# A change to a kernel

A Trainium2 kernel in raw Bass. Each change is traced through the code before it is run; then its result is given, and at the end why.

## The inputs

From the reference program:

~~~python
D_MODEL = 1024
BATCH = 1
SEQ = 512
DEPTH = 2
N_HEADS_A = 8
HEAD_DIM_A = 64
WIDTH_A = N_HEADS_A * HEAD_DIM_A
DILATED_PATTERNS = ((128, 1), (512, 4), (2048, 16))
N_POOL_GROUPS = 4
POOL_WINDOWS = (2, 4, 8, 16)
WIDTH_B = D_MODEL // 2
POOL_GROUP_DIM = WIDTH_B // N_POOL_GROUPS
MIX_WIDTH_EVEN = WIDTH_A + WIDTH_B
IN_WIDTH_EVEN = 3 * WIDTH_A + WIDTH_B
REL_BUCKETS = 32
REL_MAX_DISTANCE = 2048
N_HEADS_C = 4
INNER_C = 2 * D_MODEL
HEAD_DIM_C = INNER_C // N_HEADS_C
CONV_WIDTH = 4
QKV_BLOCK = 4
MLSTM_CHUNK = 64
D_FF = 256 * ((8 * D_MODEL // 3 + 255) // 256)
FFN_RESIDUAL = 0.5
RMS_EPS = 1e-6
N_EVEN = (DEPTH + 1) // 2
N_ODD = DEPTH // 2
kernel_name = 'hybrid_dilated_pool_mlstm_macaron'
~~~

The reference program's inputs, by name, type and shape:

~~~text
x: float32 [1, 512, 1024]
rel_bias: float32 [32, 8]
norm_gains: float32 [2, 3, 1024]
ffn_w_gate: float32 [2, 2, 1024, 2816]
ffn_w_up: float32 [2, 2, 1024, 2816]
ffn_w_down: float32 [2, 2, 2816, 1024]
ev_w_in: float32 [1, 1024, 2048]
ev_q_gain: float32 [1, 64]
ev_k_gain: float32 [1, 64]
ev_pool_w: float32 [1, 4, 128, 128]
ev_pool_scale: float32 [1, 512]
ev_w_out: float32 [1, 1024, 1024]
od_w_in: float32 [1, 1024, 4096]
od_conv_w: float32 [1, 4, 2048]
od_conv_b: float32 [1, 2048]
od_wq: float32 [1, 512, 4, 4]
od_wk: float32 [1, 512, 4, 4]
od_wv: float32 [1, 512, 4, 4]
od_w_gates: float32 [1, 6144, 8]
od_b_gates: float32 [1, 8]
od_skip: float32 [1, 2048]
od_out_gain: float32 [1, 2048]
od_w_out: float32 [1, 2048, 1024]
~~~

## The kernel

This version passes the check below. Parts that the changes do not touch are left out, as marked.

~~~python
import math
from contextlib import ExitStack
import numpy as np
import concourse.bass as bass
from concourse import mybir
F32 = mybir.dt.float32
F32R = mybir.dt.float32r
ACT = mybir.ActivationFunctionType
ALU = mybir.AluOpType
LOG_EXP = "natural_log_exp_and_others"
P = 128
T = 512
# ... lines 13 to 17 left out
SLOTS = 4
KMAX = 8
# ... lines 20 to 103 left out
def trunk(nc, xT, par_d, cst_d, hot_d, relb_d, w3_d, wgr_d, poolw_d, pick_d, gu_d, down_d, down2_d, ein_d, eout_d,
          oin_d, oout_d, skew_d, out_d):
    ctx = ExitStack()
    with ctx:
# ... lines 108 to 136 left out
        SB = KMAX * P * 4
        RING = at("RING", [P, 2 * SLOTS * KMAX * P], ring0, 0)
        RAW = [RING[:, 2 * s * KMAX * P:(2 * s + 1) * KMAX * P] for s in range(SLOTS)]
        LO = [at(f"LO{s}", [P, KMAX * P], ring0, 2 * s * SB, F32R) for s in range(SLOTS)]
        HI = [at(f"HI{s}", [P, KMAX * P], ring0, (2 * s + 1) * SB, F32R) for s in range(SLOTS)]
# ... lines 142 to 213 left out
        half_in = [sem(f"half_in{j}") for j in range(2)]
        high_made, low_made = sem("high_made"), sem("low_made")
        par_in, cst_in, hot_in, skew_out, skew_in, prep_in, out_done = (
            sem(n) for n in ("par_in", "cst_in", "hot_in", "skew_out", "skew_in", "prep_in", "out_done"))
        weights_in = [sem(f"weights_in{s}") for s in range(SLOTS)]
        hi_ready, lo_ready, unit_done = sem("hi_ready"), sem("lo_ready"), sem("unit_done")
# ... lines 220 to 241 left out
        a_rows, m_rows, rows_out, max_in, floor_in, sel_ready, a_turned, acol_ready = (
            sem(n) for n in ("a_rows", "m_rows", "rows_out", "max_in", "floor_in", "sel_ready", "a_turned",
# ... lines 244 to 268 left out
        PARTS = TT - 1
        OUT_BANKS = (6, 7, 5, 4)
        BIAS_PARTS = ((0, T), (T, BW))
        N_EIN, N_EOUT = 4 * Q_EIN, 4 * Q_EOUT
        N_V, N_POOL, N_ATTN = N_EIN + 12, N_EOUT, N_EOUT + 4
        STEPS = [(hp, i) for hp in range(HA // 2) for i in range(TT)]
        NS = len(STEPS)
        V_STEP = {2 * m - 2 + c: (m, c) for m in (1, 2, 3) for c in range(2)}
        TURN_V = {0: 0, 2: 1, 4: 2, 6: 3}
        POOL_AT = {1 + g: g for g in range(NG)}
        MIX_AT = {(6 + m if m < 7 else 14): m for m in range(8)}
        SPLIT_AT = {(1 + 2 * n if n < 7 else NS): N_POOL + n for n in range(8)}
        ATTN_AT = {4 * hp + 5: hp for hp in range(HA // 2 - 1)}
        ATTN_BANK = (5, 4, 0, 1, 2, 3, 6, 7)
        SPREAD_BANK = (4, 5, 6, 7, 5, 4, 6, 7)
        def mix_bank(m):
            return 5 - m % 2
        def read_out(eng, item):
            r = ITEM[item]
            eng.wait_ge(item_read[r % 3], r // 3 + 1)
        keys_d = nc.dram_tensor("keys_dram", (HC - 1, P, HT_, 2, T), F32R, kind="Internal").ap()
        ROW = CT * P
        STEP = 4 * ROW + 4
        blocks_d = nc.dram_tensor("blocks_dram", (3, 3 * ROW + P // 4 * STEP), F32R, kind="Internal").ap()
        zeros_out, diagonals_out, values_in = moved[4], moved[5], moved[6]
        def blocks(t, n):
            return blocks_d[t:t + n, 0:P * ROW].rearrange("t (p c z) -> p t c z", c=CT, z=P)
# ... lines 296 to 302 stand in the diff
            return skew_d[h, n, 0:T].unsqueeze(0).to_broadcast([P, T])
        def read_through(eng, item):
            for r in range(ITEM[item] - 2, ITEM[item] + 1):
                eng.wait_ge(item_read[r % 3], r // 3 + 1)
        def block_banks(p):
            return 2 * (p % 2), 2 * (p % 2) + 1
        def plain_bank(f, n):
            return n + 1 if f < 2 and 4 <= n < 7 else n % 4
        def block_count(f, p):
            return sum(FT - PLAIN[i] for i in range(f)) + p - PLAIN[f]
        def pair_count(f, p):
            same = [(i, n) for i in range(f + 1) for n in range(PLAIN[i], FT) if n % 2 == p % 2]
            return same.index((f, p)) + 1
        def early_count(f, p):
            return EARLY * f + early_index(f, p)
        def early_index(f, p):
            return p - PLAIN[f] - (p > ALONE[f])
        def has_early(f, p):
            return p != ALONE[f] and 0 <= early_index(f, p) < EARLY
        def leads(f, p):
            return has_early(f, p) and (p == PLAIN[f] or not has_early(f, p - 1))
        def early_pairs(f):
            return [p for p in range(FT) if has_early(f, p)]
        def early_tiles(f, p):
            c, first = early_index(f, p) // 4, FT - LATE[f] - 12
            return range(first) if c == 0 else range(first + 4 * c - 4, first + 4 * c)
        def early_pieces(f, p):
# ... lines 330 to 341 left out
        def _(sp):
            def load(q, j, src):
                sp.wait_ge(unit_done, 4 * q + j - 3)
                sp.dma_start(RAW[j][:, 0:src.shape[1]], src).then_inc(weights_in[j], 16)
            def load_half(q, j, src, first):
                sp.wait_ge(unit_done, 4 * q + j - 3)
                sp.dma_start(RAW[j][:].rearrange("p (m c) -> p m c", m=2),
                             src[:, :, first:first + 4 * P].rearrange("m p c -> p m c")).then_inc(weights_in[j], 16)
            def load_pair(f, p):
                b = p % 2
                sp.dma_start(ASR[:, b, 0, :], gu_d[f, 2 * p + 1, :, 0:4 * P]).then_inc(pair_in[b], 16)
                sp.dma_start(ASR[:, b, 1, :], gu_d[f, 2 * p, :, 4 * P:8 * P]).then_inc(pair_in[b], 16)
# ... lines 354 to 358 left out
            def block_ffn(f, q0, after):
# ... lines 360 to 374 left out
                for n in range(SLOTS, NU):
# ... lines 376 to 379 left out
                    load(q0 + n // 4, n % 4, gu_d[f, u])
# ... lines 381 to 389 left out
                    elif n % 2 and p == ALONE[f]:
                        load_early(p + 1)
                    elif n % 2 and has_early(f, p) and not leads(f, p):
                        load_early(p)
                for m in range(KX):
# ... lines 395 to 397 left out
                    if extra:
                        sp.dma_start(RAW[n % 4][:, 0:P], down_d[f, 8 + tile, :, 7 * P:8 * P]).then_inc(late_in[n % 4], 16)
                    sp.dma_start(RAW[n % 4][:, extra * P:LATE[f] * P], down2_d[f, tile]).then_inc(weights_in[n % 4], 16)
                if f == 0:
                    sp.wait_ge(early_done, EARLY)
                    for side in range(2):
                        rows = slice(P // 2 * side, P // 2 * side + P // 2)
# ... lines 405 to 413 left out
                                     keys[:, n, :].unsqueeze(1).to_broadcast([P // 4, 4, 4 * CT])
                                     ).then_inc(prep_in, 16)
                for j in range(SLOTS if after is not None else 0):
                    load(q0 + NU // 4 + 2, j, after[j])
                    if f == 1 and j == 0:
                        first_pairs(2)
            def projection(q0, n, src, after):
                sp.wait_ge(bank_free, 4 * q0 + 4)
                for c in range(HT_):
                    sp.dma_start(out_d[:, 2 * c:2 * c + 2, :], X[:, 2 * c:2 * c + 2, :]).then_inc(moved[c], 16)
                for i in range(1, n):
                    for j in range(SLOTS):
                        load(q0 + i, j, src[i * 4 + j])
                    if i == 3:
                        sp.wait_ge(prep_ready, 3)
                        for t in range(3):
                            for r in range(4):
                                sp.dma_start(diagonals(t, r).bitcast(F32), W3[r::4, t]).then_inc(diagonals_out, 16)
                core_rows(q0 + n)
                for j in range(SLOTS):
                    if j == 3:
                        sp.wait_ge(num_done, 5 * HC)
                    load(q0 + n, j, after[j])
            def value_blocks(h):
                if h == 0:
                    sp.wait_ge(diagonals_out, 16 + 16 * 12)
                sp.dma_start((BD if h % 2 else BD0)[:], blocks(2, 1)[:, 0, HT_ * h:HT_ * h + HT_, :].bitcast(F32)
                             ).then_inc(values_in, 16)
            def core_rows(q):
                value_blocks(0)
                sp.wait_ge(rows_out, 16)
                for h in range(HC):
                    if h + 1 < HC:
                        sp.wait_ge(item_done, ITEM[(h - 1, "v", HT_ - 1) if h else (0, "q", 0)] + 1)
                        value_blocks(h + 1)
                    if h:
                        sp.wait_ge(wt_exp, TT * h)
                    sp.dma_start(TMP[:, 6, :], head_rows(h, 0)).then_inc(max_in, 16)
                    if h == HC - 1:
                        sp.wait_ge(item_done, ITEM[(h - 1, "s", TT - 1)] + 1)
                        for c in range(HT_):
                            sp.dma_start(X[:, 2 * c:2 * c + 2, :],
                                         out_d[:, 2 * c:2 * c + 2, :]).then_inc(moved[c], 16)
                    if h:
                        sp.wait_ge(den_ready, h)
                    sp.dma_start(TMP[:, 7, :], head_rows(h, 1)).then_inc(floor_in, 16)
                sp.wait_ge(item_done, ITEM[(HC - 1, "s", TT - 1)] + 1)
            def x_tile(m):
# ... lines 462 to 474 stand in the diff
            start_half(1, 1)
            for j in range(2, SLOTS):
                sp.dma_start(RAW[j][:], gu_d[0, j]).then_inc(weights_in[j], 16)
            sp.dma_start(CST[:], cst_d).then_inc(cst_in, 16)
            sp.dma_start(W3[:], w3_d).then_inc(prep_in, 16)
            first_pairs(0)
            block_ffn(0, Q_FFN[0], ein_d)
            for n in range(4, 8):
                load(Q_EIN + n // 4, n % 4, ein_d[n])
            sp.wait_ge(bias_staged, 2)
            rows = P // HA
            sp.dma_start(skew_d.rearrange("h (r s) z -> (h r) s z", r=rows),
                         STG[:].unsqueeze(1).to_broadcast([P, P // rows, BW])).then_inc(skew_out, 16)
            for n in range(8, 16):
                load(Q_EIN + n // 4, n % 4, ein_d[8 + (n - 4) % 8])
                if n == 10:
                    sp.wait_ge(skew_out, 16)
                for h in range(2 * n - 20, 2 * n - 18) if 10 <= n < 14 else ():
                    flat = skew_d[h].rearrange("p z -> (p z)")
                    skewed = flat[P - 1:P - 1 + P * (BW - 1)].rearrange("(p z) -> p z", z=BW - 1)[:, 0:T]
                    sp.dma_start(G[:, h, :], skewed).then_inc(skew_in, 16)
            for n in range(8):
                load_half(Q_EOUT + n // 4, n % 4, eout_d[2 * (n % 4):2 * (n % 4) + 2], 0 if n >= 4 else 4 * P)
            sp.wait_ge(pv_done, 2 * NS)
            first_pairs(1)
            for j in range(SLOTS):
                load(Q_EOUT + 2, j, gu_d[1, j])
            block_ffn(1, Q_FFN[1], gu_d[2])
            block_ffn(2, Q_FFN[2], oin_d)
            projection(Q_OIN, 8, oin_d, [oout_d[PAIRED[j]] for j in range(SLOTS)])
            for n in range(4, 16):
                load(Q_OOUT + n // 4, n % 4, oout_d[n // 8 * 8 + PAIRED[n % 8]])
            for j in range(SLOTS):
                load(Q_OOUT + 4, j, gu_d[3, j])
            sp.wait_ge(unit_done, 4 * Q_FFN[3])
            first_pairs(3)
            block_ffn(3, Q_FFN[3], None)
            for m in range(KX):
                sp.wait_ge(bank_free, 4 * Q_END - 8 + m + 5)
                sp.dma_start(out_d[:, PAIRED[m], :], X[:, PAIRED[m], :]).then_inc(out_done, 16)
            sp.wait_ge(out_done, 16 * KX)
        @block.tensor
        def _(pe):
            def unit(q, j, kt, hi, lo, order=None, ready=None, bank=None):
                bank = j if bank is None else bank
                pe.wait_ge(lo_ready, 4 * q + j + 1)
                pe.wait_ge(bank_free, 4 * q + j + 1)
                products(j, bank, order or list(range(kt)), 0, kt, hi, lo, ready)
            def products(j, bank, order, n0, n1, hi, lo, ready=None):
                for n in range(n0, n1):
                    k = order[n]
                    if ready:
                        ready(k)
                    c = slice(k * P, k * P + P)
                    pe.matmul(PS[bank][:], HI[j][:, c], hi(k), start=(n == 0), stop=False)
                    pe.matmul(PS[bank][:], HI[j][:, c], lo(k), start=False, stop=False)
                    last = pe.matmul(PS[bank][:], LO[j][:, c], hi(k), start=False, stop=(n == len(order) - 1))
                if n1 == len(order):
                    last.then_inc(unit_done, 1)
            def xh(k):
                return XH[:, k, :]
            def xl(k):
                return XL[:, k, :]
            def x_tile_ready(r):
                return lambda k: pe.wait_ge(xl_ready, 8 * r + x_order(r).index(k) + 1)
            def start_of_stage(q, r):
                for n0, n1 in ((0, KX - 1), (KX - 1, KX)):
                    for j in range(2):
                        pe.wait_ge(lo_ready, 4 * q + j + 1)
                        pe.wait_ge(bank_free, 4 * q + j + 1)
                        products(j, j, x_order(r), n0, n1, xh, xl, x_tile_ready(r) if j == 0 else None)
                if r == 2:
                    unit(q, 2, KX, xh, xl)
                unit_with_norm(q, r, 3 if r == 2 else 2)
            def start_of_program():
                pe.wait_ge(mem_clear, 1)
                for n in range(WARM):
                    pe.matmul(PS[7][:], HH[:, 0, 0:P], HH[:, 0, :], start=True, stop=True)
                for n0, n1 in ((0, 2), (2, 4), (4, KX)):
# ... lines 554 to 561 stand in the diff
                unit_with_norm(0, 0, 3)
            def unit_with_norm(q, r, j=2):
                pe.wait_ge(lo_ready, 4 * q + j + 1)
                pe.wait_ge(bank_free, 4 * q + j + 1)
                products(j, j, list(range(KX)), 0, 3, xh, xl)
                norm(r)
                products(j, j, list(range(KX)), 3, KX, xh, xl)
            def norm(r):
                one = SELR[:, HC:HC + 1].to_broadcast([P, P])
                if r == 0:
                    pe.wait_ge(sel_ready, 1)
                pe.wait_ge(sq_lo, r + 1)
                pe.matmul(AUX[:], one, SQH[:], start=True, stop=False)
                pe.matmul(AUX[:], one, SQL[:], start=False, stop=True).then_inc(norm_sum, 1)
            def bias_rows():
                pe.wait_ge(bias_ready, 3)
                pe.wait_ge(std_ready, 2)
                for n, (z0, z1) in enumerate(BIAS_PARTS):
                    pe.matmul(PS[4 + n][:, 0:z1 - z0], RB[:], HOTR[:, z0:z1], start=True,
                              stop=True).then_inc(bias_sum, 1)
            def block_ffn(f, q0, r):
                base = 4 * q0
                def product(out, w_hi, w_lo, tokens, fresh=True, shares=False):
                    for k in range(4):
                        c = slice(k * P, k * P + P)
                        both = tokens(k)
                        pe.matmul(out, w_hi[:, c], both[:, 0, :], start=(fresh and k == 0), stop=False,
# ... lines 589 to 593 left out
                def chained(bank, w_hi, w_lo, tokens, fresh):
                    parts = bank.rearrange("p (m t) -> p m t", m=2)
                    for k in range(4):
                        c = slice(k * P, k * P + P)
                        pe.matmul(parts, w_hi[:, c], tokens(k), start=(fresh and k == 0), stop=False,
                                  skip_group_check=True)
                    for k in range(4):
                        c = slice(k * P, k * P + P)
# ... lines 602 to 604 left out
                def plain(tile, half):
                    t = slice(TH_ * half, TH_ * half + TH_)
# ... lines 607 to 611 left out
                def block(p):
# ... lines 613 to 616 left out
                    left, right = slice(0, 4 * P), slice(4 * P, 8 * P)
                    low, high = slice(0, TH_), slice(TH_, T)
                    pe.wait_ge(lo_ready, n + 1)
# ... lines 620 to 625 left out
                    chained(chain, HI[up][:, left], LO[up][:, left], plain(0, 0), True).then_inc(one_done, 1)
# ... lines 627 to 632 left out
                    product(up_bank[:, low], HI[up][:, right], LO[up][:, right], plain(4, 0),
# ... lines 634 to 637 left out
                    pe.wait_ge(lo_ready, n + 2)
                    product(gate_bank[:, low], HI[gate][:, right], LO[gate][:, right], form(3)).then_inc(unit_done, 1)
                def early(p):
# ... lines 641 to 645 left out
                    for half in range(2):
                        if e:
                            pe.wait_ge(early_free, 2 * e - 1 + half)
                        for k, h in enumerate(tiles):
                            col = slice((4 * half + k) * P, (4 * half + k) * P + P)
# ... lines 651 to 660 left out
                def down(m):
                    n = base + NU + m
                    pe.wait_ge(lo_ready, n + 1)
# ... lines 664 to 668 left out
                for n in range(3 if f > 1 else 4, 2 * PLAIN[f]):
                    if f < 2:
                        pe.wait_ge(lo_ready, base + n + 1)
# ... lines 672 to 681 left out
                for n0, n1 in ((0, kt - 1), (kt - 1, kt)):
                    for m in range(ahead):
                        down(m)
                        if n0:
                            pe.wait_ge(hl_ready, 22 * f + 22)
                        elif m == 0:
                            pe.wait_ge(hl_ready, 22 * f + 21)
                        products(m, m, list(range(kt)), n0, n1, hh, hl)
# ... lines 690 to 692 left out
            def even_mixer():
# ... lines 694 to 707 left out
                def spread(n, part):
                    m, bank = SPREAD[n], SPREAD_BANK[n]
                    group = slice(32 * (n % 4), 32 * (n % 4) + 32)
# ... lines 711 to 731 left out
                def scores(st):
# ... lines 733 to 736 left out
                    for half in range(2):
                        h = slice(EA * half, EA * half + EA)
# ... lines 739 to 742 left out
                def value_chunk(m, c):
                    if c == 0:
                        pe.wait_ge(lo_ready, N_V + m + 1)
# ... lines 746 to 767 left out
                def half_product(n, m, bank, k0, k1, first):
                    slot, col = n % SLOTS, m % 2 * 4 * P
                    for k in range(k0, k1):
                        c = slice(col + k * P, col + k * P + P)
                        pe.matmul(PS[bank][:], HI[slot][:, c], HH[:, first + k, :], start=(k == 0), stop=False)
                        pe.matmul(PS[bank][:], HI[slot][:, c], HL[:, first + k, :], start=False, stop=False)
                        last = pe.matmul(PS[bank][:], LO[slot][:, c], HH[:, first + k, :], start=False, stop=(k == 3))
                    if k1 == 4:
                        last.then_inc(unit_done if m % 2 else half_done, 1)
                def pooled_chunk(m):
                    n = N_POOL + m // 2
                    pe.wait_ge(lo_ready, n + 1)
# ... lines 780 to 782 left out
                    elif m == 1:
                        pe.wait_ge(v_ready, 4)
                    elif m % 2 == 0:
# ... lines 786 to 789 left out
                def attended_chunk(m, k0, k1):
                    n = N_ATTN + m // 2
                    if k0 == 0:
                        pe.wait_ge(lo_ready, n + 1)
# ... lines 794 to 796 left out
                        elif m == 1:
                            pe.wait_ge(bank_free, N_POOL + 3 + 5)
                        elif m < 4:
                            pe.wait_ge(s_shift, 2 * NS - 1 + m - 2)
                        elif m < 6:
# ... lines 802 to 859 left out
            def odd_mixer():
# ... lines 861 to 895 left out
                def query(h, c):
# ... lines 897 to 900 left out
                    else:
                        pe.wait_ge(low_made, START + CT - HT_ + c + 1)
# ... lines 903 to 911 left out
                def score(h, j):
                    if j == 0:
                        read_through(pe, (h, "q", HT_ - 1))
                    ps, tile = bank((h, "s", j)), slice(j * P, j * P + P)
# ... lines 916 to 927 left out
                for h in range(HC):
                    pe.wait_ge(blocks_in, 16 * (h + 1))
                    pe.wait_ge(values_in, 16 + 16 * (h + 1))
                    for name, c in head_order(h):
                        if name == "q":
                            query(h, c)
                        elif name == "v":
                            value(h, c)
                        elif name == "sum":
# ... lines 937 to 942 left out
                    for c in range(HT_):
                        if h:
                            pe.wait_ge(num_read, HT_ * (h - 1) + c + 1)
                        for j in range(PARTS):
                            pth, ptl = PTH[:, PO[j]:PO[j + 1]], PTL[:, PO[j]:PO[j + 1]]
                            keys = slice(j * P, j * P + P)
# ... lines 949 to 989 left out
        def _(act):
# ... lines 991 to 995 left out
            def split_hi(q, j, kt):
                act.wait_ge(weights_in[j], 16 * (q + 1))
                act.activation(HI[j][:, 0:kt * P], RAW[j][:, 0:kt * P], ACT.Copy).then_inc(hi_ready, 1)
            def split_unit(n):
                split_hi(n // SLOTS, n % SLOTS, 8)
            def gain_tile(r, n):
                m = x_order(r)[n]
                act.activation(XH[:, m, :], X[:, m, :], ACT.Copy, scale=par(C_NORM + 8 * r + m)).then_inc(xh_ready, 1)
# ... lines 1004 to 1008 left out
            def squares_high(r):
                act.wait_ge(sq_ready, 8 * r + 8)
                act.activation(SQH[:], SQ[:], ACT.Copy).then_inc(sq_hi, 1)
# ... lines 1012 to 1025 left out
            def form_inputs(f, a):
# ... lines 1027 to 1029 left out
                act.activation(MID[:, 0, :], X[:, a, TH_:T], ACT.Copy, scale=par(gain + a))
                act.activation(MID[:, 2:4, :], X[:, 4 + a, :].rearrange("p (h t) -> p h t", h=2), ACT.Copy,
                               scale=par(gain + 4 + a)).then_inc(form_in, 1)
            def form_split(f, a):
                act.wait_ge(form_made, 4 * f + a + 1)
                act.activation(BF[:, a, :, :], BFR[:, a, :, :], ACT.Copy).then_inc(form_hi, 1)
# ... lines 1036 to 1042 left out
            def block_ffn(f, q0, r, after):
                base = 4 * q0
                def split(n, cols):
                    j = n % SLOTS
                    act.wait_ge(weights_in[j], 16 * ((base + n) // 4 + 1))
                    if LATE[f] == 7 and NU <= n < NU + KX:
                        act.wait_ge(late_in[j], 16 * (2 * (f - 1) + (n - NU) // SLOTS + 1))
                    act.activation(HI[j][:, cols], RAW[j][:, cols], ACT.Copy).then_inc(hi_ready, 1)
                def sums_split(p, i):
# ... lines 1052 to 1056 left out
                    act.activation(ASH[:, p % 2, 2 * i:2 * i + 2, :], ASR[:, p % 2, 2 * i:2 * i + 2, :],
                                   ACT.Copy).then_inc(sum_hi, 1)
# ... lines 1059 to 1061 left out
                def h_high(p):
# ... lines 1063 to 1065 left out
                    act.activation(HH[:, p % 8, :], SG[:, p % 2, :], ACT.Copy).then_inc(hh_ready, 1)
                def early_split(p):
                    n = len(early_tiles(f, p))
                    act.wait_ge(early_in, 16 * early_loads(f, p))
                    act.activation(two_halves(DHI, n), two_halves(DRAW, n), ACT.Copy).then_inc(early_hi, 1)
                def halves(ap):
                    return ap.rearrange("p (h t) -> p h t", h=2)
                def copy_one(p):
# ... lines 1074 to 1077 left out
                    act.activation(MIDS[:, :, 0, :], halves(PS[4 + p % 2]), ACT.Copy).then_inc(one_copied, 1)
                def copy_five(p):
                    up_bank, gate_bank = block_banks(p)
                    act.wait_ge(five_done, block_count(f, p) + 1)
                    act.activation(PS[gate_bank][:, TH_:T], PS[up_bank][:, TH_:T], ACT.Copy).then_inc(five_copied, 1)
                def copy_six(p):
                    act.wait_ge(six_done, block_count(f, p) + 1)
                    act.activation(MIDS[:, :, 1, :], halves(PS[4 + p % 2]), ACT.Copy).then_inc(six_copied, 1)
                def copy_seven(p):
# ... lines 1087 to 1090 left out
                    act.activation(MID[:, 4, :], PS[4 + p % 2][:, TH_:T], ACT.Copy).then_inc(seven_copied, 1)
                whole, right = slice(0, KMAX * P), slice(4 * P, KMAX * P)
                now, first, late = GAIN_OF[f], PLAIN[f], slice(0, LATE[f] * P)
# ... lines 1094 to 1120 left out
                elif f == 1:
# ... lines 1122 to 1192 left out
                for m in range(KX):
# ... lines 1194 to 1197 left out
                    elif after:
# ... lines 1199 to 1201 left out
            def even_mixer():
                act.wait_ge(hot_in, 64)
                act.activation(HOTR[:], HOT[:], ACT.Copy).then_inc(bias_ready, 1)
                act.activation(RB[:].rearrange("p (h r) -> p h r", h=HA),
                               RELB[:].unsqueeze(2).to_broadcast([P, HA, P // HA]), ACT.Copy).then_inc(bias_ready, 1)
                def staged(n):
                    z0, z1 = BIAS_PARTS[n]
                    act.wait_ge(bias_sum, n + 1)
                    act.activation(STG[:, z0:z1], PS[4 + n][:, 0:z1 - z0], ACT.Copy).then_inc(bias_staged, 1)
                def window_mean(g):
                    mean = WSUM[:, g % 2, PAD:]
                    act.wait_ge(window_sum, g + 1)
                    act.activation(mean, mean, ACT.Copy, scale=1.0 / WINDOWS[g]).then_inc(mean_ready, 1)
                for n in range(12):
# ... lines 1216 to 1223 left out
                    if n == 7:
                        act.wait_ge(prep_in, 48)
                        act.activation(PICKR[:], PICK[:], ACT.Copy).then_inc(pick_ready, 1)
                    if n == 8:
# ... lines 1228 to 1231 left out
                        act.activation(ROWH[:], TMP[:, 4, :], ACT.Copy).then_inc(row_hi, 1)
# ... lines 1233 to 1242 left out
                def turned(st):
                    _, i = STEPS[st]
                    n = (i + 1) * P
                    for half in range(2):
# ... lines 1247 to 1250 left out
                        act.activation(TMP[:, 4 + 2 * (st % 2) + half, 0:n], PS[2 + half][:, 0:n],
                                       ACT.Copy).then_inc(pt_ready, 1)
                def attended(hp):
                    act.wait_ge(pv_done, 8 * hp + 8)
                    act.activation(HH[:, hp, :], PS[6 + hp % 2][:], ACT.Copy).then_inc(attn_hi, 1)
                for st in range(NS + 1):
# ... lines 1257 to 1264 left out
                    if st in TURN_V:
                        m = TURN_V[st]
                        act.wait_ge(v_turned, m + 1)
                        act.activation(V[:, 0:4, m * P:m * P + P], PS[4][:].rearrange("p (j f) -> p j f", j=TT),
                                       ACT.Copy).then_inc(v_ready, 1)
                    if st in POOL_AT:
                        g = POOL_AT[st]
                        act.wait_ge(pool_mm, g + 1)
                        act.activation(HH[:, 4 + g, :], PS[7][:], ACT.Copy, scale=par(C_PSC + g)).then_inc(pool_hi, 1)
# ... lines 1274 to 1284 left out
            def odd_mixer():
# ... lines 1286 to 1288 left out
                def gates():
                    act.wait_ge(gate_sum, CT // 4)
                    act.wait_ge(mem_clear, 3)
                    for g in range(4):
                        rows = slice(32 * g, 32 * g + 2 * HC)
# ... lines 1294 to 1302 left out
                def keys_high_part(i):
                    n = (i + HT_) % CT
                    if i < CT:
                        act.wait_ge(xc_ready, n + 1)
                        act.wait_ge(moved[n % HT_], X_OUT + 16 * (i // HT_))
                        act.activation(KEYS[0][:, n % HT_, 0, :], XC[:, n, :], ACT.Copy).then_inc(high_made, 1)
                def keys_out(i):
                    if 1 <= i <= CT - HT_:
                        act.wait_ge(low_made, START + i)
                        act.dma_start(keys_d[(i - 1) // HT_, :, (i - 1) % HT_].bitcast(F32), KEYS[0][:, (i - 1) % HT_].bitcast(F32)).then_inc(moved[(i - 1) % HT_], 16)
                def query_high_part(h, c):
                    r = ITEM[(h, "q", c)]
                    act.wait_ge(item_done, r + 1)
                    act.activation(QH[:, c, :], PS[5 + r % 3][:], ACT.Copy).then_inc(high_made, 1)
                for lq in range(8):
                    for j in range(SLOTS):
# ... lines 1319 to 1339 left out
                        if c == CT + 10:
# ... lines 1341 to 1343 left out
                            act.dma_start(skew_d[0:HC, 0:2, 0:T], TMP[0:HC, 2:4, :]).then_inc(rows_out, 16)
                def y_high(h, c):
                    if h >= 0:
                        act.wait_ge(y_ready, HT_ * h + c + 1)
                        act.activation(YH[:, HT_ * h + c, :], XC[:, HT_ * h + c, :], ACT.Copy).then_inc(yh_ready, 1)
# ... lines 1349 to 1353 left out
                def square_numerator(h, c):
                    if h >= 0:
# ... lines 1356 to 1358 left out
                        elif h and c < 3:
# ... lines 1360 to 1365 left out
                def value_high(h, c):
                    r = ITEM[(h, "v", c)]
                    act.wait_ge(item_done, r + 1)
                    act.activation(VH[:, HT_ * h + c, 0:T - P], PS[5 + r % 3][:, 0:T - P], ACT.Copy).then_inc(vh_ready, 1)
                    act.activation(VLAST[:, c, :], PS[5 + r % 3][:, T - P:], ACT.Copy).then_inc(vh_ready, 1)
                def sum_high_part(h):
                    act.wait_ge(key_sum, (TT - 1) * (h + 1))
                    act.activation(SUMH[:], WT[0], ACT.Copy).then_inc(sum_high, 1)
                def weight(h, j):
# ... lines 1375 to 1378 left out
                    elif h:
# ... lines 1380 to 1382 left out
                def product_high(h, j):
                    read_out(act, (h, "s", j))
                    act.activation(PTH[:, PO[j]:PO[j + 1]], WT[j], ACT.Copy).then_inc(pth_ready, 1)
# ... lines 1386 to 1412 left out
                    y_high(h - 2, 2)
                    y_high(h - 2, 3)
                    if h == HC - 1:
                        split_hi(Q_OOUT, 0, 8)
                        split_hi(Q_OOUT, 1, 8)
                    sum_high_part(h)
                    for c in range(3):
                        square_numerator(h, c)
                square_numerator(HC - 1, 3)
                denominator(HC - 1)
                split_hi(Q_OOUT, 2, 8)
                split_hi(Q_OOUT, 3, 8)
                root(HC - 1)
                for lq in range(4):
                    for j in range(SLOTS):
                        residual_tile(Q_OOUT + lq, j, 5 if lq >= 2 else None, 4 * (lq % 2) + j)
                        split_hi(Q_OOUT + lq + 1, j, 8)
                        if lq >= 2:
                            forms_behind(3, 4 * (lq % 2) + j)
                        if lq == 0:
                            y_high(HC - 2, j)
                        elif lq == 1 and j < 2:
                            y_high(HC - 1, 2 * j)
                            y_high(HC - 1, 2 * j + 1)
            act.dma_start(PAR[:], par_d).then_inc(par_in, 16)
            act.wait_ge(small_ready, 1)
            act.activation(ATT[:, 0, 0:1], EPST[:], ACT.Copy)
# ... lines 1440 to 1455 stand in the diff
            start_half(1, 1)
            for m in range(KX):
                if m in (2, 6):
                    split_hi(0, 2 if m == 2 else 3, 8)
                square_tile(0, m)
            act.wait_ge(cst_in, 16)
            act.activation(SELR[:], CST[:, K_ROW:K_ROW + HC + 1], ACT.Copy).then_inc(sel_ready, 1)
            block_ffn(0, Q_FFN[0], 1, True)
            squares_high(1)
            norm(1)
            even_mixer()
            block_ffn(1, Q_FFN[1], 3, True)
            block_ffn(2, Q_FFN[2], 4, True)
            squares_high(4)
            norm(4)
            odd_mixer()
            block_ffn(3, Q_FFN[3], None, False)
        @block.vector
        def _(dve):
            steps = [0]
            def link(ins):
                steps[0] += 1
                ins.then_inc(vector_step, 1)
                dve.wait_ge(vector_step, steps[0])
            def split_lo(q, j, kt):
                dve.wait_ge(hi_ready, 4 * q + j + 1)
                dve.tensor_tensor(LO[j][:, 0:kt * P], RAW[j][:, 0:kt * P], HI[j][:, 0:kt * P].bitcast(F32),
                                  ALU.subtract).then_inc(lo_ready, 1)
            def split_unit(n):
                split_lo(n // SLOTS, n % SLOTS, 8)
            def new_x_tile(r, n):
                m = x_order(r)[n]
                dve.wait_ge(xh_ready, 8 * r + n + 1)
                dve.scalar_tensor_tensor(XL[:, m, :], X[:, m, :], par(C_NORM + 8 * r + m), XH[:, m, :].bitcast(F32),
                                         ALU.mult, ALU.subtract).then_inc(xl_ready, 1)
# ... lines 1491 to 1497 left out
            def squares_low(r):
                dve.wait_ge(sq_hi, r + 1)
                dve.tensor_tensor(SQL[:], SQ[:], SQH[:].bitcast(F32), ALU.subtract).then_inc(sq_lo, 1)
# ... lines 1501 to 1510 left out
            def form(f, a):
                gain, done = C_NORM + 8 * GAIN_OF[f], 4 * f + a
                dve.wait_ge(form_in, done + 1)
                dve.scalar_tensor_tensor(BFR[:, a, 0, :], X[:, a, 0:TH_], par(gain + a), MID[:, 0, :], ALU.mult,
                                         ALU.subtract).then_inc(form_step, 1)
                dve.tensor_tensor(BFR[:, a, 1, :], MID[:, 3, :], MID[:, 0, :], ALU.subtract)
                dve.wait_ge(form_step, 2 * done + 1)
                dve.scalar_tensor_tensor(BFR[:, a, 2, :], BFR[:, a, 0, :], -1.0, MID[:, 3, :], ALU.mult,
                                         ALU.subtract).then_inc(form_step, 1)
                dve.wait_ge(form_step, 2 * done + 2)
                dve.scalar_tensor_tensor(BFR[:, a, 3, :], BFR[:, a, 2, :], -1.0, MID[:, 2, :], ALU.mult,
                                         ALU.subtract).then_inc(form_made, 1)
            def form_split(f, a):
                dve.wait_ge(form_hi, 4 * f + a + 1)
                dve.tensor_tensor(BFL[:, a, :, :], BFR[:, a, :, :], BF[:, a, :, :].bitcast(F32),
                                  ALU.subtract).then_inc(form_lo, 1)
# ... lines 1527 to 1533 left out
            def block_ffn(f, q0, r, after):
                base = 4 * q0
                def split(n, cols):
                    j = n % SLOTS
                    dve.wait_ge(hi_ready, base + n + 1)
                    dve.tensor_tensor(LO[j][:, cols], RAW[j][:, cols], HI[j][:, cols].bitcast(F32),
                                      ALU.subtract).then_inc(lo_ready, 1)
                def sums_second(p):
                    b, q = p % 2, (base + 2 * p) // 4
                    dve.wait_ge(weights_in[2 * b], 16 * (q + 1))
                    dve.wait_ge(pair_sum[b], 16 * pair_count(f, p))
                    dve.tensor_tensor(ASR[:, b, 2, :], ASR[:, b, 1, :], RAW[2 * b][:, 0:4 * P],
                                      ALU.add).then_inc(sum_made, 1)
                def sums_third(p):
                    b, g = p % 2, block_count(f, p)
                    dve.wait_ge(sum_made, 2 * g + 1)
                    dve.tensor_tensor(ASR[:, b, 3, :], ASR[:, b, 2, :], RAW[2 * b][:, 4 * P:8 * P],
                                      ALU.add).then_inc(sum_made, 1)
                def sums_split(p, i):
                    g = block_count(f, p)
                    dve.wait_ge(sum_hi, 2 * g + 1 + i)
                    dve.tensor_tensor(ASL[:, p % 2, 2 * i:2 * i + 2, :], ASR[:, p % 2, 2 * i:2 * i + 2, :],
                                      ASH[:, p % 2, 2 * i:2 * i + 2, :].bitcast(F32), ALU.subtract).then_inc(sum_lo, 1)
# ... lines 1557 to 1595 left out
                def early_split(p):
                    dve.wait_ge(early_hi, early_count(f, p) + 1)
                    n = len(early_tiles(f, p))
                    dve.tensor_tensor(two_halves(DLO, n), two_halves(DRAW, n), two_halves(DHI, n).bitcast(F32),
                                      ALU.subtract).then_inc(early_lo, 1)
# ... lines 1601 to 1605 left out
                whole, right = slice(0, KMAX * P), slice(4 * P, KMAX * P)
                now, first, late = GAIN_OF[f], PLAIN[f], slice(0, LATE[f] * P)
# ... lines 1608 to 1634 left out
                elif f == 1:
# ... lines 1636 to 1682 left out
                for p in range(first, FT):
# ... lines 1684 to 1703 left out
                    elif nxt:
# ... lines 1705 to 1726 left out
                def split_behind(m):
                    if m < 4:
                        split(NU + 4 + m, late)
                    elif after:
                        split(NU + 4 + m, whole)
                for m in range(KX):
# ... lines 1733 to 1735 left out
                    if after:
                        new_x_tile(r, m)
                    if f == 1 and m == KX - 2:
                        split_behind(m)
                    elif f == 1:
# ... lines 1741 to 1746 left out
            def even_mixer():
# ... lines 1748 to 1759 left out
                dve.tensor_tensor(low, RELB[P // 2:, :].unsqueeze(2).to_broadcast([P // 2, HA, P // HA]),
                                  low.bitcast(F32), ALU.subtract).then_inc(bias_ready, 1)
                for n in range(12):
# ... lines 1763 to 1767 left out
                    if n == 8:
                        dve.wait_ge(row_hi, 1)
                        dve.tensor_tensor(ROWL[:], TMP[:, 4, :], ROWH[:].bitcast(F32), ALU.subtract).then_inc(row_lo, 1)
# ... lines 1771 to 1800 left out
                def attended(hp):
                    dve.wait_ge(attn_hi, hp + 1)
                    dve.tensor_tensor(HL[:, hp, :], PS[6 + hp % 2][:], HH[:, hp, :].bitcast(F32),
                                      ALU.subtract).then_inc(attn_lo, 1)
                dve.wait_ge(skew_in, 16 * HA)
                for st in range(NS):
# ... lines 1807 to 1813 left out
                    if st - 1 in POOL_AT:
                        g = POOL_AT[st - 1]
                        dve.wait_ge(pool_hi, g + 1)
                        dve.scalar_tensor_tensor(HL[:, 4 + g, :], PS[7][:], par(C_PSC + g),
                                                 HH[:, 4 + g, :].bitcast(F32), ALU.mult,
                                                 ALU.subtract).then_inc(pool_lo, 1)
# ... lines 1820 to 1825 left out
                for m in range(9):
# ... lines 1827 to 1833 left out
                    if m:
                        new_x_tile(2, m - 1)
                        if m == 2:
                            dve.wait_ge(lo_ready, N_ATTN + 4)
                            split_unit(N_ATTN + 4)
                        elif m == 4:
# ... lines 1840 to 1842 left out
            def odd_mixer():
# ... lines 1844 to 1851 left out
                def keys_low_part(i):
                    n = (i + HT_) % CT
                    dve.wait_ge(high_made, START + i + 1)
                    keys = KEYS[0][:, n % HT_]
                    dve.tensor_tensor(keys[:, 1, :], XC[:, n, :], keys[:, 0, :].bitcast(F32),
                                      ALU.subtract).then_inc(low_made, 1)
                def gate_rows_m():
# ... lines 1859 to 1862 left out
                    link(dve.tensor_tensor(la, la, fg, ALU.subtract))
                    link(dve.tensor_tensor_scan(fg, ones[0:HC, 0:1].to_broadcast([HC, T]), la, 0.0, ALU.mult,
                                                ALU.add))
                    dve.tensor_tensor(la, PS[5][0:HC, :], fg, ALU.subtract).then_inc(a_rows, 1)
# ... lines 1867 to 1918 left out
                def value_low(h, c):
                    ps, read = item(h, "v", c)
                    dve.wait_ge(vh_ready, 2 * (HT_ * h + c) + 2)
                    dve.tensor_tensor(VL[:, c, 0:T - P], ps[:, 0:T - P], VH[:, HT_ * h + c, 0:T - P].bitcast(F32),
                                      ALU.subtract).then_inc(read, 1)
                def query_low(h, c):
                    ps, read = item(h, "q", c)
                    dve.wait_ge(high_made, START + CT + HT_ * h + c + 1)
                    dve.tensor_tensor(QL[:, c, :], ps[:], QH[:, c, :].bitcast(F32), ALU.subtract).then_inc(read, 1)
# ... lines 1928 to 1931 left out
                def weighted_low(h, j):
                    dve.wait_ge(pth_ready, PARTS * h + j + 1)
                    dve.tensor_tensor(PTL[:, PO[j]:PO[j + 1]], WT[j], PTH[:, PO[j]:PO[j + 1]].bitcast(F32),
                                      ALU.subtract).then_inc(ptl_ready, 1)
# ... lines 1936 to 1942 left out
                def sum_low_part(h):
                    dve.wait_ge(sum_high, h + 1)
                    dve.tensor_tensor(SUML[:], WT[0], SUMH[:].bitcast(F32), ALU.subtract).then_inc(sum_low, 1)
# ... lines 1946 to 2005 left out
                def out_tile(lq, j):
                    if lq < 2:
                        dve.wait_ge(moved[PAIRED[4 * lq + j] // 2], X_BACK)
                    residual_add(Q_OOUT + lq, j, 4 * (lq % 2) + j, 1.0, OUT_BANKS[j] if lq == 0 else None)
                    if lq >= 2:
                        new_x_tile(5, 4 * (lq % 2) + j)
                    split_lo(Q_OOUT + lq + 1, j, 8)
                    if lq >= 2:
                        forms_behind(3, 4 * (lq % 2) + j)
                dve.wait_ge(moved[0], X_BACK)
                residual_add(Q_OOUT, 0, 0, 1.0, OUT_BANKS[0])
                split_lo(Q_OOUT, 3, 8)
                for c in range(HT_):
                    scale_numerator(HC - 1, c)
                split_lo(Q_OOUT + 1, 0, 8)
                add_skip(HC - 1, 0)
                add_skip(HC - 1, 1)
                out_tile(0, 1)
                add_skip(HC - 1, 2)
                add_skip(HC - 1, 3)
                out_tile(0, 2)
                out_tile(0, 3)
                for lq in range(1, 4):
                    for j in range(SLOTS):
                        out_tile(lq, j)
            dve.memset(EPST[:], EPS).then_inc(small_ready, 1)
            dve.wait_ge(par_in, 16)
# ... lines 2033 to 2046 stand in the diff
            start_half(1, 1)
            for m in range(KX):
                if m in (2, 6):
                    split_lo(0, 2 if m == 2 else 3, 8)
                square_sum(0, m)
            block_ffn(0, Q_FFN[0], 1, True)
            squares_low(1)
            norm(1)
            even_mixer()
            block_ffn(1, Q_FFN[1], 3, True)
            block_ffn(2, Q_FFN[2], 4, True)
            squares_low(4)
            norm(4)
            odd_mixer()
            block_ffn(3, Q_FFN[3], None, False)
        @block.gpsimd
        def _(pool):
            steps = [0]
            def link(ins):
                steps[0] += 1
                ins.then_inc(pool_step, 1)
                pool.wait_ge(pool_step, steps[0])
            def square_tile(r, m):
                pool.wait_ge(sqt_ready, 8 * r + m + 1)
                if m:
                    pool.wait_ge(sq_ready, 8 * r + m)
# ... lines 2073 to 2075 left out
            def split_unit(n):
                j = n % SLOTS
                pool.wait_ge(hi_ready, n + 1)
                pool.tensor_tensor(LO[j][:], RAW[j][:], HI[j][:].bitcast(F32), ALU.subtract).then_inc(lo_ready, 1)
            def block_ffn(f, r):
                def add_pair(p):
                    b = p % 2
                    gate_left = gu_d[f, 2 * p, :, 0:4 * P].unsqueeze(1).to_broadcast([P, 2, 4 * P])
# ... lines 2084 to 2087 left out
                for p in range(FT):
# ... lines 2089 to 2093 left out
                    pool.tensor_tensor(HL[:, p % 8, :], SG[:, p % 2, :], HH[:, p % 8, :].bitcast(F32),
                                       ALU.subtract).then_inc(hl_ready, 1)
                for m in range(KX if r is not None else 0):
                    square_tile(r, m)
            def pool_group(g):
# ... lines 2099 to 2116 left out
                pool.tensor_tensor(x[:, PAD:], mean, x[:, PAD:], ALU.subtract).then_inc(diff_ready, 1)
# ... lines 2118 to 2132 left out
            def joined_weights():
# ... lines 2134 to 2143 left out
                pool.tensor_tensor(W3[:, 1], W3[:, 3], high.bitcast(F32), ALU.subtract).then_inc(prep_ready, 1)
# ... lines 2145 to 2152 left out
            def keys_back(h):
# ... lines 2154 to 2156 left out
                else:
                    pool.wait_ge(unit_done, 4 * Q_OOUT - SLOTS + 2)
                    for c in range(HT_):
                        pool.wait_ge(moved[c], X_OUT + 48)
# ... lines 2161 to 2166 left out
            def y_low(h, c):
                n = HT_ * h + c
                pool.wait_ge(yh_ready, n + 1)
                pool.tensor_tensor(YL[:, n, :], XC[:, n, :], YH[:, n, :].bitcast(F32),
                                   ALU.subtract).then_inc(yl_ready, 1)
# ... lines 2172 to 2182 left out
            for n in range(N_POOL, N_POOL + 8):
                if n == N_POOL:
                    pool.wait_ge(lo_ready, N_POOL)
# ... lines 2186 to 2196 left out
            for h in range(HC):
# ... lines 2198 to 2221 left out
                elif h == 3:
# ... lines 2223 to 2225 left out
                    pool.wait_ge(lo_ready, 4 * Q_OOUT + 1)
                    y_low(1, 2)
                    y_low(1, 3)
            pool.wait_ge(lo_ready, 4 * Q_OOUT + 4)
# ... lines 2230 to 2284 left out
~~~

## The check

Each version is built for the chip and then run in the instruction-level simulator with its race detector on. The run must end, and the outputs must be finite and agree with the reference within bounds. A version can fail by a data race, a semaphore race, a deadlock, NaN or inf, wrong values, a read of memory that it has not written, or a refusal by the build. The simulator fills memory that was never written with NaN and refuses most reads of bytes that still belong to an earlier tile.

## Change 1, to the kernel above

~~~diff
--- before.py
+++ after.py
@@ -296,7 +296,7 @@
         def diagonals(t, i):
             groups = blocks_d[t, i * ROW:i * ROW + P // 4 * STEP].rearrange("(g z) -> g z", z=STEP)
             return groups[:, 0:ROW].rearrange("g (c z) -> g c z", z=P)[:, :, 0:4]
-        X_OUT, X_BACK, START = 32, 96, 2
+        X_OUT, X_BACK, START = 32, 96, 4
         def squared(h, c):
             return (TMP[:, 2, :], SQ[:], SQX[:], SQY[:] if h == HC - 1 else TMP[:, 5, :])[c]
         def head_rows(h, n):
@@ -462,13 +462,14 @@
                 sp.dma_start(X[:, m, :], xT[:, m, :]).then_inc(moved[m], 16)
             def start_half(j, side):
                 cols = slice(4 * P * side, 4 * P * side + 4 * P)
-                sp.dma_start(RAW[j][:, cols], gu_d[0, j, :, cols]).then_inc(weights_in[j] if side else half_in[j], 16)
-            x_tile(0)
-            start_half(0, 0)
-            x_tile(1)
-            start_half(1, 0)
-            x_tile(2)
-            x_tile(3)
+                sp.dma_start(RAW[j][:, cols], gu_d[0, j, :, cols]).then_inc(weights_in[j], 16)
+            def start_quarter(j, side):
+                cols = slice(2 * P * side, 2 * P * side + 2 * P)
+                sp.dma_start(RAW[j][:, cols], gu_d[0, j, :, cols]).then_inc(half_in[j], 16)
+            for side in range(2):
+                for j in range(2):
+                    x_tile(2 * side + j)
+                    start_quarter(j, side)
             start_half(0, 1)
             for m in range(4, KX):
                 x_tile(m)
@@ -554,8 +555,8 @@
                     for j in range(2):
                         if n0 == 4:
                             pe.wait_ge(lo_ready, j + 1)
-                        elif n0 == 0:
-                            pe.wait_ge(low_made, j + 1)
+                        else:
+                            pe.wait_ge(low_made, n0 + j + 1)
                             pe.wait_ge(bank_free, j + 1)
                         products(j, j, list(range(KX)), n0, n1, xh, xl, x_tile_ready(0) if j == 0 else None)
                 unit(0, 2, KX, xh, xl)
@@ -1440,16 +1441,19 @@
             act.wait_ge(par_in, 16)
             def start_half(j, side):
                 cols = slice(4 * P * side, 4 * P * side + 4 * P)
-                act.wait_ge(weights_in[j] if side else half_in[j], 16)
-                act.activation(HI[j][:, cols], RAW[j][:, cols], ACT.Copy).then_inc(hi_ready if side else high_made, 1)
+                act.wait_ge(weights_in[j], 16)
+                act.activation(HI[j][:, cols], RAW[j][:, cols], ACT.Copy).then_inc(hi_ready, 1)
+            def start_quarter(j, side):
+                cols = slice(2 * P * side, 2 * P * side + 2 * P)
+                act.wait_ge(half_in[j], 16 * side + 16)
+                act.activation(HI[j][:, cols], RAW[j][:, cols], ACT.Copy).then_inc(high_made, 1)
             def start_tile(m):
                 act.wait_ge(moved[m], 16)
                 gain_tile(0, m)
-            for j in range(2):
-                start_tile(j)
-                start_half(j, 0)
-            start_tile(2)
-            start_tile(3)
+            for side in range(2):
+                for j in range(2):
+                    start_tile(2 * side + j)
+                    start_quarter(j, side)
             start_half(0, 1)
             for m in range(4, KX):
                 start_tile(m)
@@ -2033,14 +2037,18 @@
             dve.tensor_scalar(QG[:], par(C_QG), EA ** -0.5, None, ALU.mult).then_inc(bank_free, SLOTS)
             def start_half(j, side):
                 cols = slice(4 * P * side, 4 * P * side + 4 * P)
-                dve.wait_ge(hi_ready if side else high_made, j + 1)
+                dve.wait_ge(hi_ready, j + 1)
                 dve.tensor_tensor(LO[j][:, cols], RAW[j][:, cols], HI[j][:, cols].bitcast(F32),
-                                  ALU.subtract).then_inc(lo_ready if side else low_made, 1)
-            for j in range(2):
-                new_x_tile(0, j)
-                start_half(j, 0)
-            new_x_tile(0, 2)
-            new_x_tile(0, 3)
+                                  ALU.subtract).then_inc(lo_ready, 1)
+            def start_quarter(j, side):
+                cols = slice(2 * P * side, 2 * P * side + 2 * P)
+                dve.wait_ge(high_made, 2 * side + j + 1)
+                dve.tensor_tensor(LO[j][:, cols], RAW[j][:, cols], HI[j][:, cols].bitcast(F32),
+                                  ALU.subtract).then_inc(low_made, 1)
+            for side in range(2):
+                for j in range(2):
+                    new_x_tile(0, 2 * side + j)
+                    start_quarter(j, side)
             start_half(0, 1)
             for m in range(4, KX):
                 new_x_tile(0, m)
~~~

### Trace

1. The hunks in order.
 - Hunk 1: `START` goes from 2 to 4. It offsets waits on `high_made` and `low_made` in the odd mixer.
 - Hunk 2 (sp): the left half loads of RAW[0] and RAW[1] (512 columns, on `half_in[j]`) become two quarter loads of 256 columns each on the same `half_in[j]`. x tiles 0 to 3 are interleaved as x0, q(0,0), x1, q(1,0), x2, q(0,1), x3, q(1,1).
 - Hunk 3 (pe): for n0 of 0 and 2 the wait is `low_made >= n0 + j + 1`, followed by the `bank_free` wait.
 - Hunk 4 (act): quarter splits into HI on `high_made`.
 - Hunk 5 (dve): quarter splits into LO on `low_made`.

2. Columns. `start_quarter(j, side)` covers 256*side to 256*side+256, so sides 0 and 1 cover 0:512. `start_half(j, 1)` covers 512:1024. Weight tile k uses columns 128k to 128k+128. k = 0,1 lie in quarter 0, k = 2,3 in quarter 1, and k = 4..7 in the right half. The PE ranges (0,2), (2,4), (4,KX) match these, with KX taken as 8 from the `8 * r` counts. All bytes of RAW[0] and RAW[1] are still loaded.

3. `half_in[j]` receives two DMAs of 16 each. ACT waits `16 * side + 16`: 16 for side 0 and 32 for side 1. Does anything order the second DMA after the wait for 16? The sp lines are:
   `x_tile(0); start_quarter(0,0); x_tile(1); start_quarter(1,0); x_tile(2); start_quarter(0,1)`
 No sp wait stands between the two quarters of one j. `x_tile` is only `sp.dma_start(X[:, m, :], xT[:, m, :]).then_inc(moved[m], 16)`. Both quarters can therefore be in flight together on one semaphore.

4. What the chip does with that: the Trainium skill's DMA page says a DMA's engines finish independently, each adding 1 to the semaphore. With two DMAs in flight on one semaphore, a wait for 16 can pass on early increments of the second before the first has landed. It advises one semaphore per in-flight slot. Here `act.wait_ge(half_in[0], 16)` is meant for quarter 0, while quarter 1's increments also reach `half_in[0]`. That is a wait different increments can meet.

5. Does the passing code share semaphores among unordered DMAs elsewhere? `prep_in` takes several loads and `out_done` takes eight, but `sp.wait_ge(out_done, 16 * KX)` waits for the full total, where all increments are needed. `act.wait_ge(hot_in, 64)` looks like a total as well. `pair_in[b]` takes two DMAs in `load_pair`; its waits are left out.
 `weights_in[j]` is reused with `sp.wait_ge(unit_done, 4 * q + j - 3)` before each load, which orders each new increment behind the consumer of the previous value. `moved[c]` in `projection` is preceded by a `bank_free` wait.
 One looser case is `skew_in`, waited at its total `16 * HA`. `diagonals_out` is waited as `16 + 16 * 12`, seemingly a total too. `max_in` in `core_rows` is preceded for h > 0 by `sp.wait_ge(wt_exp, TT * h)`, so its increments are gated.
 `prep_in` has `act.wait_ge(prep_in, 48)`, whose producers are partly left out. No printed line shows an intermediate wait with a later ungated increment as plainly as the new `half_in` pair.

6. Did the old `half_in[j]` have the hazard? It had a single DMA for each j and a wait of 16, the total. The old `start_half(j, 1)` went to `weights_in[j]`, a different semaphore. The split onto two semaphores kept those two in-flight DMAs apart. The new code puts two on one.

7. Can queue order save it? Both DMAs come from the sync queue. The DMA page states that completion is not FIFO per issuing engine; on one SDMA engine the semaphore increment is a strongly ordered write landing after that engine's earlier writes. Both quarters have a 128-partition slowest dimension, so each uses 16 engines. Suppose engine 0 has posted both its increments while engine 15 has posted none: the sum can reach 16 with engine 15's quarter-0 bytes missing. So the order is not guaranteed on the chip, and quarter 0 of RAW could be read stale. This is a semaphore race in kind; a data race on RAW would follow from it. In a simulator whose DMAs finish in order the values would be right, yet a race detector looks at ordering, not at the values of one run.

8. `high_made`. ACT increments in order: (0,0), (1,0), (0,1), (1,1) give 1, 2, 3, 4. DVE waits `2 * side + j + 1`: 1, 2, 3, 4. These match. `low_made` from DVE runs 1 to 4 likewise. PE waits for n0 = 0: 1, 2; for n0 = 2: 3, 4. These match, and each DVE step covers the quarter used.

9. `START = 4`. The preamble now leaves `high_made` and `low_made` at 4 instead of 2. The odd mixer waits `START + i + 1` and `START + CT - HT_ + c + 1`, so it is consistent where printed. The left-out lines presumably use the name START; nothing printed shows a literal.

10. The `bank_free` wait. Its placement in the `else` now runs at n0 = 2 also: `bank_free >= j + 1`. DVE adds SLOTS = 4 in the QG line before any split, so the wait closes at once.

11. `hi_ready` and `lo_ready`. `start_half(0,1)` and `start_half(1,1)` still yield 1 and 2 on each; `split_hi(0, 2, 8)` follows. `weights_in[j]` gets one DMA in this phase, so 16 is its total here. These are unchanged.

12. Deadlock. ACT order: tile 0, q(0,0), tile 1, q(1,0), tile 2, q(0,1), tile 3, q(1,1). DVE uses the same order with `xh_ready >= n + 1`, and sp loads in that order. PE with j = 0 waits on `x_tile_ready(0)` for k = 2 and 3, and nothing upstream waits on PE. `x_order(0)` is left out, but it is the same function for all engines. No cycle appears.

13. Weighing. Counts, columns and order all hold except for `half_in[j]`: two DMAs in flight with `act.wait_ge(half_in[j], 16 * side + 16)` waiting at the intermediate value 16. Nothing on sp orders the second increment behind that wait, since no `sp.wait_ge` sits between them. The fault is present on every schedule as an ordering gap and comes at the start of the program, before anything else changed. Forecast: the race detector reports a semaphore race on `half_in[0]`. The remaining doubt is whether the detector credits same-queue DMAs with order.

Verdict before the run: it fails with a semaphore race (chance of passing: 17 in 100).

### Result

The version failed with a semaphore race.

~~~text
SemaphoreRace: Activation (I-13374) waits for semaphore $108 half_in0 >= 16, which can be met by SP (I-117) (incremented it to 16) and also by SP (I-121) (incremented it to 32): on hardware the wait may pass after either.
~~~

## Trying a fix

Step 7 of the trace found this: Activation (I-13374) is `act.wait_ge(half_in[0], 16)`; SP (I-117) and SP (I-121) load quarters 0 and 1, counting to 16 and 32. No semaphore is spare, so `half_in` goes by `side` and each wait takes its full 32.

~~~diff
--- before.py
+++ after.py
@@ -466,5 +466,5 @@
             def start_quarter(j, side):
                 cols = slice(2 * P * side, 2 * P * side + 2 * P)
-                sp.dma_start(RAW[j][:, cols], gu_d[0, j, :, cols]).then_inc(half_in[j], 16)
+                sp.dma_start(RAW[j][:, cols], gu_d[0, j, :, cols]).then_inc(half_in[side], 16)
             for side in range(2):
                 for j in range(2):
@@ -1446,5 +1446,5 @@
             def start_quarter(j, side):
                 cols = slice(2 * P * side, 2 * P * side + 2 * P)
-                act.wait_ge(half_in[j], 16 * side + 16)
+                act.wait_ge(half_in[side], 32)
                 act.activation(HI[j][:, cols], RAW[j][:, cols], ACT.Copy).then_inc(high_made, 1)
             def start_tile(m):
~~~

`half_in[0]` now counts only quarter 0 of both units and `half_in[1]` only quarter 1, so 32 is the total of each and no other increment can meet the wait. No semaphore is added. `start_quarter(0, side)` on ACT now also needs the load for unit 1, but SP issues these loads without a wait, so no cycle arises. What remains is a left-out wait on `high_made` or `low_made` that still assumes 2. Chance of passing: 92 in 100.

The patched version passed the check.

The pass confirms that waits at the full 32 remove the race, and it exposed no second fault; the patched version was not run on a chip. The fault is cured with more order than needed: ACT's copy of unit 0's quarter now also waits for unit 1's load, so that overlap is given up. "No semaphore is spare" rests on no printed line. No other printed place needs mending.

## Why change 1 failed

The message names two increments that can meet one wait, and the Trainium skill's DMA page warns of two DMAs in flight on one semaphore. The rule is that a wait races with an increment it does not count when the wait can also be met by that increment, which is ordered neither after the wait nor after the increments it counts. On a chip the values could be wrong, since ACT could copy stale RAW columns into HI; no run on a chip is shown. Before the change, `half_in[j]` had a single DMA.

The trace in hindsight. The forecast was right. Steps 3, 4 and 7 decided it, and they hold. The result settles the doubt in step 13 about "whether the detector credits same-queue DMAs with order": it does not for this pair. Step 9 ("presumably use the name START"), step 12 on `x_order`, step 2 on KX, and step 5 on `pair_in` and `prep_in` rested on left-out lines or a guess. The patched version passed with `START` at 4, and no second fault showed.

To carry over. When one load is split into several DMAs, check each wait at an intermediate count of a semaphore that a second DMA also raises: it races when it can also be met by the second increment, which is ordered neither after that wait nor after the increments it counts. If DMAs without such an order have to share a semaphore, group them so that every wait takes the full total of the group, and check what each consumer then waits for beyond its own data.
